# Transformer block: gated convolution, compressed and windowed attention, mixing, MLP, per-layer embedding

A Trainium2 kernel in Tile, and a series of changes to it. Each change is traced through the code, then its result is given.

The kernel runs one block over 256 tokens and a width of 2048. Most fp32 matmul operands are split into a high part written by ScalarE and a low part written by VectorE, and TensorE adds the high and low products in PSUM. `wstat` and `xstat` stream weight chunks through the rotating tags `raw`, `whi` and `wlo`, keep one PSUM bank per output, and hand the finished bank to an evacuation function where one is given; `Seven` replaces part of these products by seven block products. Large tiles share the one-slot tags `X`, `B` and `O`. Tracked accesses order writers and readers, while `after` adds issue order on a single engine.

## The inputs

The reference program's inputs, by name, type and shape:

~~~text
x: float32 [1, 256, 2048]
p: float32 [1, 1, 256, 256]
w_in: float32 [1, 2048, 15408]
conv_w: float32 [1, 3, 2048]
cmp_pe_k: float32 [1, 32, 128]
cmp_w1_k: float32 [1, 4096, 256]
cmp_w2_k: float32 [1, 256, 128]
cmp_pe_v: float32 [1, 32, 128]
cmp_w1_v: float32 [1, 4096, 256]
cmp_w2_v: float32 [1, 256, 128]
w_conv_out: float32 [1, 2048, 2048]
w_attn_out: float32 [1, 2048, 2048]
w_mix_out: float32 [1, 2048, 2048]
ln1_g: float32 [1, 2048]
ln1_b: float32 [1, 2048]
w_mlp_up: float32 [1, 2048, 8192]
w_mlp_down: float32 [1, 8192, 2048]
w_ple: float32 [1, 256, 2048]
w_ple_gate: float32 [1, 2048, 2048]
ln2_g: float32 [1, 2048]
ln2_b: float32 [1, 2048]
rel_bias: float32 [32, 16]
~~~

## The kernel

This version passes the check below. Parts that the changes do not touch are left out, as marked.

~~~python
from contextlib import ExitStack, nullcontext
import numpy as np
import concourse.bass as bass
import concourse.tile as tile
from concourse import mybir
from concourse._compat import with_exitstack
from concourse.masks import make_identity
F32 = mybir.dt.float32
F32R = mybir.dt.float32r
AF = mybir.ActivationFunctionType
ALU = mybir.AluOpType
AX = mybir.AxisListType
P = 128
T = 256
NT = T // P
D = 2048
KT = D // P
DFF = 4 * D
NH, NKV, HD = 16, 4, 128
CMP_LEN, CMP_STRIDE = 32, 16
NCMP = (T - CMP_LEN) // CMP_STRIDE + 1
HID = 2 * HD
NB = 32
PLE = 256
LN_EPS = 1e-5
NEG = -1e30
ALPHA = 2.0 ** 0.25
SCALE = HD ** -0.5
GELU_C = 0.7978845608028654
LOG_STARTS = (16, 23, 32, 46, 64, 91, 128, 182)
C_BG, C_CG, C_HX, C_Q = 0, D, 2 * D, 3 * D
C_KC, C_VC, C_KS, C_VS, C_KW, C_VW = (4 * D + 512 * i for i in range(6))
C_NG = 4 * D + 512 * 6
C_MA = C_NG + 3 * NH
C_MB = C_MA + D
@with_exitstack
def block_kernel(ctx: ExitStack, tc: tile.TileContext, x, p, w_in, conv_w, cmp_pe_k, cmp_w1_k, cmp_w2_k,
# ... lines 38 to 44 left out
    const = ctx.enter_context(tc.tile_pool(name="const", bufs=1))
    big = ctx.enter_context(tc.tile_pool(name="big", bufs=1))
    wp = ctx.enter_context(tc.tile_pool(name="wp", bufs=1))
    dram = ctx.enter_context(tc.tile_pool(name="dram", bufs=1, space=bass.MemoryType.DRAM))
    psum = ctx.enter_context(tc.tile_pool(name="psum", bufs=1, space=bass.MemoryType.PSUM))
    def f32(ap):
        return ap.bitcast(F32)
    def after(ins):
        return tc.issue_after(ins) if ins is not None else nullcontext()
    def split(src, hi, lo):
        last_hi[0] = nc.scalar.activation(hi, src, AF.Copy).ins
        last_lo[0] = nc.vector.tensor_sub(lo, src, f32(hi)).ins
        return last_lo[0]
    last_hi, last_lo, last_whi, last_wlo, last_raw = [None], [None], [None], [None], [None]
    def on_rows(src):
        return src.rearrange("(k p) n -> p k n", p=P)
    def wchunk(src, nk, n, behind=None):
        raw = wp.tile([P, nk, n], F32, tag="raw", name="raw", bufs=4)
        last_raw[0] = nc.sync.dma_start(raw, src).ins
        hi = wp.tile([P, nk, n], F32R, tag="whi", name="whi", bufs=4)
        lo = wp.tile([P, nk, n], F32R, tag="wlo", name="wlo", bufs=3)
        low, high = behind if isinstance(behind, tuple) else (behind, None)
        with after(high):
            last_whi[0] = nc.scalar.activation(hi, raw, AF.Copy).ins
        with after(low):
            last_wlo[0] = nc.vector.tensor_sub(lo, raw, f32(hi)).ins
        return hi, lo
    def wstat(src, c0, mov, evac, r0=0, nk=4, ahead=None, behind=None, ps=None):
        apart = ps is not None
        if not apart:
            ps = [mm([P, 2, T]) for _ in range(2)]
        for k0 in range(0, KT, nk):
            hi, lo = wchunk(on_rows(src[r0 + k0 * P:r0 + (k0 + nk) * P, c0:c0 + 256]), nk, 256,
                            behind(k0 // nk) if behind is not None else None)
            if ahead is not None:
                for kk in range(nk):
                    ahead(k0 + kk)
            def high(kk, f):
                last_mm[0] = nc.tensor.matmul(
                    ps[f].rearrange("p a t -> p (a t)"), hi[:, kk, f * P:(f + 1) * P],
                    mov[:, k0 + kk].rearrange("p a t -> p (a t)"), start=(k0 + kk == 0),
                    stop=(k0 + kk == KT - 1), skip_group_check=True).ins
            def low(kk, f):
                last_mm[0] = nc.tensor.matmul(ps[f][:, 1, :], lo[:, kk, f * P:(f + 1) * P],
                                              mov[:, k0 + kk, 0, :], start=False, stop=False,
                                              skip_group_check=True).ins
            last = k0 + nk == KT
            parts_ = (low, high) if last and ahead is None or ahead is None and k0 // nk % 2 == 1 else (high, low)
            if apart:
                order = [(part, kk, f) for part in parts_ for f in range(2) for kk in range(nk)]
                if last:
                    order.sort(key=lambda o: o[2])
            else:
                order = [(part, kk, f) for part in parts_ for kk in range(nk) for f in range(2)]
            for part, kk, f in order:
                part(kk, f)
            yield
        for f in range(2 if evac is not None else 0):
            evac(f, ps[f][:, 0, :], ps[f][:, 1, :])
    def xstat(src, c0, n, sta, evac, r0=0, nkt=KT, ahead=None, behind=None, ps=None, kt0=0):
        if ps is None:
            ps = [mm([P, n]) for _ in range(NT)]
        for k2 in range(nkt // 2):
            hi, lo = wchunk(on_rows(src[r0 + k2 * 256:r0 + (k2 + 1) * 256, c0:c0 + n]), 2, n,
                            behind(k2) if behind is not None else None)
            for kk in range(2):
                kt = 2 * k2 + kk
                if ahead is not None:
                    ahead(kt)
                for t in range(NT):
                    ts = slice(t * P, (t + 1) * P)
                    nc.tensor.matmul(ps[t], sta[:, kt0 + kt, 0, ts], hi[:, kk, :], start=(kt == 0), stop=False)
                    nc.tensor.matmul(ps[t], sta[:, kt0 + kt, 1, ts], hi[:, kk, :], start=False, stop=False)
                for t in range(NT):
                    ts = slice(t * P, (t + 1) * P)
                    last_mm[0] = nc.tensor.matmul(ps[t], sta[:, kt0 + kt, 0, ts], lo[:, kk, :], start=False,
                                                  stop=(kt == nkt - 1)).ins
            yield
        for t in range(NT):
            evac(t, ps[t])
    last_mm = [None]
    shared = []
    turns_of = {"mm": 0, "sc": 0}
    def psum_tile(shape, kind):
        at = {"mm": (0, 1, 2, 3), "sc": (4, 5), "tp": (6,), "po": (7,)}[kind]
        n = turns_of.get(kind, 0)
        turns_of[kind] = n + 1
        return psum.tile(shape, F32, tag=f"b{at[n % len(at)]}", name=kind)
    def mm(shape):
        if not shared:
            return psum_tile(shape, "mm")
        shared.append(None)
        return bank((len(shared) - 2) % 4)
    def bank(i):
        return psum.tile([P, 512], F32, tag=f"b{(2, 3, 0, 1, 4, 5, 6, 7)[i]}", name="s")
    def run(*gens):
        for g in gens:
            for _ in g:
                pass
    def chain(*gens):
        for g in gens:
            yield from g
    def weave(main, places, side):
        done = 0
        for at, _ in enumerate(main):
            while done < len(places) and places[done] <= at:
                next(side, None)
                done += 1
        run(side)
    def evenly(n_side, n_main):
        return [i * n_main // n_side for i in range(n_side)]
    ident = const.tile([P, P], F32, name="ident")
    make_identity(nc, ident)
    NV = (3 + 2) * KT
    vecT = const.tile([P, NV], F32, name="vecT")
    gate = const.tile([P, NT, 3 * NH], F32, name="gate")
    mhalf = const.tile([P, 1], F32, name="mhalf")
    nc.gpsimd.memset(mhalf, -0.5)
    mhalf1 = const.tile([P, 1], F32, name="mhalf1")
    X = big.tile([P, KT, 2, T], F32R, tag="X", name="xT")
    O1 = big.tile([P, 2, 8 * T], F32, tag="O", name="O1")
    craw = O1[:, 0].rearrange("p (i h t) -> p i h t", i=2, h=NKV)
    turns = ("tp", "sc", "po", "sc")
    def transposed(nat, kt, behind=None):
        if shared:
            tp = bank(5 + kt // 2 % 3).rearrange("p (k t) -> p k t", k=2)
        else:
            tp = psum_tile([P, 2, T], turns[kt // 2 % len(turns)])
        with after(behind):
            for k in range(2):
                for t in range(NT):
                    nc.tensor.transpose(tp[:, k, t * P:(t + 1) * P], nat[:, t, (kt + k) * P:(kt + k + 1) * P],
                                        ident)
        return tp
    def add_to(dst):
        def evac(f, a, b):
            nc.scalar.activation(dst[:, f, :], a, AF.Copy)
            nc.vector.tensor_add(dst[:, f, :], dst[:, f, :], b)
        return evac
    def split_to(pool, put):
        def evac(f, a, b):
            m = pool.tile([P, T], F32, tag="ev", name="ev")
            nc.scalar.activation(m, a, AF.Copy)
            nc.vector.tensor_add(m, m, b)
            split(m, *put(f))
        return evac
    def back(a, first, *dims):
        return bass.AP(tensor=a.tensor, offset=a.offset + first, ap=[list(a.ap[0])] + [list(d) for d in dims])
    att = ctx.enter_context(ExitStack())
    ap = att.enter_context(tc.tile_pool(name="att", bufs=2))
    KN = 4 * P + 16
    AT = {(0, 1): 0, (0, 0): P, (1, 0): 2 * P, (2, 0): 3 * P, (1, 1): 3 * P + 16}
    kT = ap.tile([P, NKV, 2, KN], F32R, name="kT", bufs=1)
    vn = ap.tile([P, 2, NT, 2, 512], F32R, name="vn", bufs=1)
    vst = ap.tile([P, NKV, 2, HD], F32R, name="vst", bufs=1)
    rm = ap.tile([P, 4], F32, name="rm", bufs=1)
    pc = ap.tile([P, NT, 2, 4, 16], F32R, name="pc", bufs=1)
    rd = dram.tile([NH, 384], F32, name="rd")
    with tc.tile_pool(name="front", bufs=1) as fp:
        xnat = big.tile([P, NT, D], F32, tag="B", name="xnat")
        def x_load(kt):
            nc.sync.dma_start(xnat[:, :, kt * P:(kt + 2) * P],
                              x[:, kt * P:(kt + 2) * P].rearrange("(t p) d -> p t d", p=P))
        x_split = []
        def x_turn(kt):
            tp = transposed(xnat, kt, last_mm[0])
            low = split(tp, X[:, kt:kt + 2, 0, :], X[:, kt:kt + 2, 1, :])
            x_split.append((low, last_hi[0]))
        def x_ahead(kt):
            if kt % 2 == 0 and kt + 2 < KT:
                x_load(kt + 2)
                x_turn(kt + 2)
        warm = fp.tile([P, 1], F32, name="warm")
        nc.scalar.activation(warm, mhalf, AF.Copy)
        x_load(0)
        idle = X[:, KT - 1].rearrange("p a t -> p (a t)")
        nc.vector.memset(f32(idle), 0.0)
        for _ in range(3):
            pw = psum_tile([P, 512], "po")
            last_mm[0] = nc.tensor.matmul(pw, idle[:, :P], idle, start=True, stop=True).ins
        x_turn(0)
        run(wstat(w_in, C_KC, X, add_to(craw[:, 0, 0:2]), nk=2, ahead=x_ahead, behind=lambda k: x_split[k]))
        vecs = fp.tile([NV, P], F32, name="vecs")
        nc.gpsimd.dma_start(vecs[:3 * KT, :], conv_w.rearrange("k (c p) -> (k c) p", p=P))
        nc.gpsimd.dma_start(vecs[3 * KT:4 * KT, :], ln1_g.rearrange("o (c p) -> (o c) p", p=P))
        nc.gpsimd.dma_start(vecs[4 * KT:, :], ln1_b.rearrange("o (c p) -> (o c) p", p=P))
        tp = psum_tile([P, NV], "tp")
        with after(last_mm[0]):
            nc.tensor.transpose(tp, vecs, ident[:NV, :NV])
        nc.vector.tensor_copy(vecT, tp)
        tab = fp.tile([NB + 1, NH], F32, name="tab")
        nc.vector.memset(tab, NEG)
        nc.gpsimd.dma_start(tab[:NB, :], rel_bias)
        oh = ap.tile([NB + 1, 384], F32, tag="s1", name="oh")
        nc.gpsimd.dma_start(oh, onehot)
        nc.gpsimd.dma_start(rm, rowmask)
        pr = psum_tile([NH, 384], "sc")
        with after(last_mm[0]):
            nc.tensor.matmul(pr, tab, oh, start=True, stop=True)
        rv = ap.tile([NH, 384], F32, tag="s1", name="rv")
        nc.scalar.activation(rv, pr, AF.Copy)
        nc.gpsimd.dma_start(rd, rv)
        pn = fp.tile([CMP_LEN, 2, HD], F32, name="pn")
        peT = fp.tile([P, 2, CMP_LEN], F32, name="peT")
        tp = psum_tile([P, 2, CMP_LEN], "tp")
        for i, pe in enumerate((cmp_pe_k, cmp_pe_v)):
            nc.gpsimd.dma_start(pn[:, i, :], pe[0])
            with after(last_mm[0]):
                nc.tensor.transpose(tp[:, i, :], pn[:, i, :], ident[:CMP_LEN, :CMP_LEN])
        nc.vector.tensor_copy(peT, tp)
        run(wstat(w_in, C_KC + 256, X, add_to(craw[:, 0, 2:4])))
        nb = NKV * NCMP
        blk = big.tile([P, 2, CMP_LEN, 2, NKV * NCMP], F32R, tag="B", name="blk")
        craw_v = [wstat(w_in, C_VC + 256 * h, X, add_to(craw[:, 1, 2 * h:2 * h + 2])) for h in range(2)]
        def blocks(i):
            r = craw[:, i]
            bk = O1[:, 1, :CMP_LEN * nb].rearrange("p (l h c) -> p l h c", l=CMP_LEN, h=NKV)
            for h in range(NKV):
                view = bass.AP(tensor=r.tensor, offset=r.offset + T * h,
                               ap=[list(r.ap[0]), [1, CMP_LEN], [CMP_STRIDE, NCMP]])
                with after(last_wlo[0]):
                    nc.vector.tensor_tensor(bk[:, :, h, :], view,
                                            peT[:, i, :, None].to_broadcast([P, CMP_LEN, NCMP]), op=ALU.add)
                hs_ = slice(h * NCMP, (h + 1) * NCMP)
                split(bk[:, :, h, :], blk[:, i, :, 0, hs_], blk[:, i, :, 1, hs_])
                yield
        def compress(i, w1, w2):
            w2s = fp.tile([P, 2, HD], F32, tag="w2s", name="w2s")
            nc.gpsimd.dma_start(w2s, w2[0].rearrange("(e p) d -> p e d", p=P))
            ph = psum_tile([2 * nb, HID], "po")
            for l4 in range(CMP_LEN // 4):
                hi, lo = wchunk(on_rows(w1[0][l4 * 512:(l4 + 1) * 512, :]), 4, HID)
                for part in (hi, lo):
                    for k in range(4):
                        l = 4 * l4 + k
                        nc.tensor.matmul(ph, blk[:, i, l].rearrange("p a n -> p (a n)"), part[:, k, :],
                                         start=(part is hi and l == 0), stop=(part is lo and l == CMP_LEN - 1))
                if i == 0 and l4 >= 4:
                    next(blocks_v)
                yield
            hs = fp.tile([2 * nb, HID], F32, tag="hs", name="hs")
            nc.scalar.activation(hs, ph, AF.Copy)
            yield
            tp = psum_tile([P, 2, 2, 64], "tp")
            for e in range(2):
                nc.tensor.transpose(tp[:, e].rearrange("p a n -> p (a n)")[:, :2 * nb],
                                    hs[:, e * P:(e + 1) * P], ident[:2 * nb, :2 * nb])
            both = tp.rearrange("p e a n -> p e (a n)")
            g0 = fp.tile([P, 2, nb], F32, tag="g0", name="g0")
            g1 = fp.tile([P, 2, nb], F32, tag="g1", name="g1")
# ... lines 295 to 311 left out
            else:
                hx = fp.tile([P, 2, NKV, 8, 16], F32, name="hx")
# ... lines 314 to 328 left out
                low0 = fp.tile([P, NKV, HD], F32, name="low0")
# ... lines 330 to 334 left out
        def v_window(lo_cols):
            def evac(t, ps):
                if lo_cols:
                    split(ps, vn[:, 1, t, 0, :280], vn[:, 1, t, 1, :280])
                else:
                    split(ps[:, :232], vn[:, 1, t, 0, 280:], vn[:, 1, t, 1, 280:])
                    nc.scalar.activation(gate[:, t, :], ps[:, 232:], AF.Sigmoid)
            return evac
        def keys(i, h):
            def evac(f, a, b):
                m = ap.tile([P, T], F32, tag="ev", name="ev")
                nc.scalar.activation(m, a, AF.Copy)
                nc.vector.tensor_add(m, m, b)
                k = kT[:, 2 * h + f]
                first, step = AT[i, 0], AT[i, 1] - AT[i, 0]
                split(m.rearrange("p (k t) -> p k t", k=2),
                      *(back(k, n * KN + first, (step, 2), (1, P)) for n in range(2)))
            return evac
# ... lines 353 to 359 left out
    o = big.tile([P, NH, T], F32, tag="O", name="o")
    aT = big.tile([P, KT, 2, T], F32R, tag="B", name="aT")
    def q_block(j, q):
        def put(h):
            return split_to(ap, lambda f: (q[:, 2 * h + f, 0, :], q[:, 2 * h + f, 1, :]))
        return [wstat(w_in, C_Q + j * 512 + 256 * h, X, put(h)) for h in range(2)]
    def conv_block(cp, c):
        cg = cp.tile([P, 2, T], F32, tag="cg", name="cg")
        z = cp.tile([P, 2, T + 2], F32, tag="z", name="z")
        cv = cp.tile([P, 2, T], F32, tag="cv", name="cv")
        def ev_hx(f, a, b):
            nc.vector.memset(z[:, f, 0:2], 0.0)
            nc.scalar.activation(z[:, f, 2:], a, AF.Copy)
            nc.vector.tensor_add(z[:, f, 2:], z[:, f, 2:], b)
            nc.vector.tensor_mul(z[:, f, 2:], z[:, f, 2:], cg[:, f, :])
            w = c + f
            nc.vector.tensor_scalar(cv[:, f, :], z[:, f, 0:T], vecT[:, w:w + 1], None, op0=ALU.mult)
            for k in (1, 2):
                nc.vector.scalar_tensor_tensor(cv[:, f, :], z[:, f, k:k + T], vecT[:, k * KT + w:k * KT + w + 1],
                                               cv[:, f, :], op0=ALU.mult, op1=ALU.add)
        def ev_bg(f, a, b):
            nc.scalar.activation(cg[:, f, :], a, AF.Copy)
            nc.vector.tensor_add(cg[:, f, :], cg[:, f, :], b)
            nc.vector.tensor_mul(cv[:, f, :], cv[:, f, :], cg[:, f, :])
            split(cv[:, f, :], aT[:, c + f, 0, :], aT[:, c + f, 1, :])
# ... lines 385 to 387 left out
    def attend(j, q):
        bias = ap.tile([P, 4, T], F32, tag="bias", name="bias", bufs=1)
        nc.scalar.dma_start(bias, bass.AP(tensor=rd.tensor, offset=rd.offset + 4 * j * 384,
                                          ap=[[1, P], [384, 4], [1, T]]))
        cb = ap.tile([P, NT, 4, 16], F32, tag="cb", name="cb", bufs=1)
# ... lines 393 to 396 left out
        cs = [ap.tile([P, NT, 2, 16], F32, tag="cs", name="cs") for _ in range(2)]
        def scores(g):
            hh = 4 * j + g
            s_all[g] = []
            for t in range(NT):
                s = ap.tile([P, 2, t + 1, P], F32, tag=f"s{t}", name="s")
                m = ap.tile([P, 6], F32, name="m", bufs=4)
# ... lines 404 to 437 left out
        def compressed(pair):
            s, h0 = cs[pair], 12 * j + 6 * pair
            st = ap.tile([P, 2, NT, 2], F32, tag="cst", name="cst", bufs=1)
# ... lines 441 to 453 left out
        def compressed_turn():
            tp = psum_tile([P, NT, P], "tp")
            for t in range(NT):
                nc.tensor.transpose(tp[:, t, :], f32(pc[:, t]).rearrange("p g n c -> p (g n c)"), ident)
            pcT = ap.tile([P, NT, P], F32R, tag="pcT", name="pcT", bufs=1)
            nc.scalar.activation(pcT, tp, AF.Copy)
            return pcT
        def turn(s, t, pT, g):
            tp = psum_tile([P, 2, t + 1, P], "tp")
            for b in range(2):
                for k in range(t + 1):
                    nc.tensor.transpose(tp[:, b, k, :], s[:, b, 1 - k if t and b == 0 else k], ident)
            split(tp, pT[:, 0, :, t:2 * t + 1, g, :], pT[:, 1, :, t:2 * t + 1, g, :])
        def values(pair, pT, pcT):
            po = psum_tile([P, NT, 2, P], "po")
            vs = slice(j * P, (j + 1) * P)
# ... lines 470 to 486 left out
        for g in range(4):
# ... lines 488 to 490 left out
            if g % 2 == 0:
                pT = ap.tile([P, 2, 2, 3, 2, P], F32R, tag="pT", name="pT", bufs=1)
# ... lines 493 to 501 left out
    with tc.tile_pool(name="conv", bufs=1) as cp:
        q = ap.tile([P, 4, 2, T], F32R, tag="q", name="q", bufs=1)
        run(*q_block(0, q))
        for j in range(4):
            dense = conv_block(cp, 4 * j) + conv_block(cp, 4 * j + 2)
            if j < 3:
                nxt = ap.tile([P, 4, 2, T], F32R, tag="q", name="q", bufs=1)
# ... lines 509 to 513 left out
    post = ctx.enter_context(tc.tile_pool(name="post", bufs=2))
    post.tile([P, 320], F32, tag="gap", name="gap", bufs=1)
    late = ctx.enter_context(tc.tile_pool(name="late", bufs=1))
    ya = post.tile([P, NT, D], F32, tag="Y", name="ya", bufs=1)
    def sums_to(m, dst):
        sa = post.tile([P, 4, P], F32, tag="pn", name="sa", bufs=1)
        step = m.ap[1][0]
        nc.vector.tensor_sub(sa[:, 0:2, :], back(m, P, (-P, 2), (1, P)), back(m, step + P, (-step, 2), (1, P)))
        nc.vector.tensor_sub(sa[:, 2, :], sa[:, 0, :], m[:, 0, :P])
        nc.vector.tensor_add(sa[:, 3, :], sa[:, 2, :], m[:, 1, :P])
        split(sa, dst[:, :, 0, :], dst[:, :, 1, :])
    class Seven:
        def __init__(self, rows, c0, mat, raw, t, forms, b, t0, n=8, p0=0):
            self.rows, self.c0, self.mat, self.raw, self.t, self.forms, self.b, self.t0, self.n, self.p0 = (
                rows, c0, mat, raw, t, forms, b, t0, n, p0)
            self.raws, self.ts, self.sums, self.acc, self.onto, self.first = {}, {}, {}, {}, {}, p0
        def load(self, p):
            self.raws[p] = self.raw(p)
            with after(last_raw[0]):
                nc.sync.dma_start(self.raws[p], self.rows[:, p, :, self.c0:self.c0 + 1024])
        def b_forms(self, p):
            b = self.forms[:, self.b(p):self.b(p) + 4]
            split(back(self.raws[p], 0, (1536, 2), (1, 512)), b[:, 0:2], b[:, 2:4])
        def t_sums(self, p):
            r = self.raws[p]
            t13, t24 = (self.ts.setdefault(p, self.t(p)))[:2]
            nc.vector.tensor_tensor(t13, back(r, 0, (1536, 2), (1, 512)),
                                    r[:, 0, None, 512:].to_broadcast([P, 2, 512]), op=ALU.add)
            nc.vector.tensor_add(t24[:, 0], t13[:, 1], r[:, 0, :512])
            nc.vector.tensor_add(t24[:, 1], t24[:, 0], r[:, 1, :512])
        def t_forms(self, p):
            i, t = self.t0, self.ts[p]
            if len(t) == 3:
                split(t[2], self.forms[:, i:i + 4], self.forms[:, i + 4:i + 8])
            else:
                for i, t in zip((i, i + 2), t):
                    split(t, self.forms[:, i:i + 2], self.forms[:, i + 4:i + 6])
        def products(self, p, which):
            b, t0 = self.b(p), self.t0
            for n in which:
# ... lines 554 to 562 left out
                for i, (a, w) in enumerate(((0, hi), (1, hi), (0, lo))):
                    last_mm[0] = nc.tensor.matmul(self.acc[n], first[:, a, :], self.forms[:, w, :],
                                                  start=(p == self.first and i == 0 and n not in self.onto),
                                                  stop=(p == self.n - 1 and i == 2),
                                                  skip_group_check=n in self.onto).ins
        def second(self, own):
            for q in range(self.p0, self.n, 2):
                ps = self.onto.get(2) or (self.acc[1] if own is None else own)
                nk = min(2, self.n - q)
                hi, lo = wchunk(self.rows[:, q:q + nk, 1, self.c0:self.c0 + 512], nk, 512)
                for k in range(nk):
                    for i, (a, w) in enumerate(((0, hi), (1, hi), (0, lo))):
                        last_mm[0] = nc.tensor.matmul(ps, self.mat[:, 2 * (q + k) + 1, a, 0:P], w[:, k, :],
                                                      start=(own is not None and q + k == 0 and i == 0),
                                                      stop=(q + k == self.n - 1 and i == 2),
                                                      skip_group_check=own is None).ins
                yield
    def in_pairs(w):
        return w.rearrange("(q k p) n -> p q k n", k=2, p=P)
    def gate_seven(c_gate, raw):
        return Seven(in_pairs(w_in), c_gate + 1024, X, raw,
                     lambda p: [post.tile([P, 2, 512], F32, tag="m2", name="t") for _ in range(2)], None,
                     lambda p: 0, 4)
    def side(sv, tag):
        def x_sums(p):
            m = post.tile([P, 2, T], F32, tag=tag, name="m", bufs=1 if tag == "pT" else 2)
            nc.vector.tensor_add(m, f32(sv.mat[:, 2 * p:2 * p + 2, 0, :]), f32(sv.mat[:, 2 * p:2 * p + 2, 1, :]))
            sv.sums[p] = sv.forms[:, 12 + p % 2 * 2:14 + p % 2 * 2].rearrange("p a (c b t) -> p (a c) b t", c=2, b=2)
            sums_to(m, sv.sums[p])
        if not sv.raws:
            sv.load(0)
            yield
        for i in range(4 * sv.n + 1):
            p, r = divmod(i, 4)
            if r == 0 and p > 0:
                sv.products(p - 1, (5, 7, 6, 4))
            if p < sv.n:
                if r == 0:
                    x_sums(p)
                    sv.b_forms(p)
                elif r == 1:
                    sv.t_sums(p)
                    if p < sv.n - 1:
                        sv.load(p + 1)
                elif r == 2:
                    sv.t_forms(p)
                else:
                    sv.products(p, (1, 3))
            yield
    def branch(c_gate, w, sta, sv, g, put, after_seven, last_two, close_at, meanwhile=lambda: iter(())):
        sg = {}
        def gate_block(j):
            sg[j] = post.tile([P, NT, 512], F32, tag="sg", name="sg")
            return xstat(w_in, c_gate + j * 512, 512, X,
                         lambda t, ps: nc.scalar.activation(sg[j][:, t, :], ps, AF.Sigmoid), ps=[bank(0), bank(1)])
        def out_block(j, banks, ahead=None):
            return xstat(w, j * 512, 512, sta, lambda t, ps: put(j, t, ps, sg[j][:, t, :]), ps=banks, ahead=ahead)
        sevens = side(sv, "pT")
# ... lines 621 to 626 left out
        u = [post.tile([P, 2, 512], F32, tag="m2", name="u") for _ in range(2)]
# ... lines 628 to 650 left out
        return sg
    def put_a(j, t, ps, sg):
        nc.vector.tensor_mul(ya[:, t, j * 512:(j + 1) * 512], ps, sg)
    seven_a = gate_seven(C_MA, lambda p: late.tile([P, 2, 1024], F32, tag="rs", name="rs", bufs=1))
    seven_a.forms = post.tile([P, 16, 512], F32R, tag="C", name="forms", bufs=1)
# ... lines 656 to 658 left out
    def o_split():
        oT.append(post.tile([P, KT, 2, T], F32R, tag="C", name="oT", bufs=1))
    def o_turn(j, sg):
        def ahead(kt):
            k = kt // 4 if j == 2 else kt // 2
            if (kt % 4 == 0 if j == 2 else kt % 2 == 0) and k < 4:
                c = 2 * k + 8 * (j - 2)
                with after(last_whi[0]), after(last_wlo[0]):
                    split(o[:, c:c + 2, :], oT[0][:, c:c + 2, 0, :], oT[0][:, c:c + 2, 1, :])
        return ahead
    seven_b = gate_seven(C_MB, lambda p: tr[-1][:, p % 2])
    tr = []
    def next_load():
        tr.append(big.tile([P, 2, 2, 1024], F32, tag="O", name="tr"))
        seven_b.load(0)
        yield
    branch(C_MA, w_conv_out, aT, seven_a, ya[:, :, 1024:], put_a, o_split, o_turn, (0, 2, 3, 5, 6), next_load)
    seven_b.forms = big.tile([P, 16, 512], F32R, tag="B", name="forms")
    g_mix = late.tile([P, NT, 1024], F32, tag="rs", name="g", bufs=1)
    mixes = []
    def put_mix(j, t, ps, sg):
        nc.vector.tensor_mul(sg, ps, sg)
        nc.vector.tensor_add(sg, sg, ya[:, t, j * 512:(j + 1) * 512])
    def mix_tile():
        mixes.append(big.tile([P, KT, 2, T], F32R, tag="B", name="mix"))
    def mix_turn(todo):
        def ahead(kt):
            if kt in todo:
                j, nat, k = todo[kt]
                k0 = 4 * j + k
                tp = transposed(nat, k)
                split(tp, mixes[0][:, k0:k0 + 2, 0, :], mixes[0][:, k0:k0 + 2, 1, :])
        return ahead
    def mix_turns(j, sg):
        if j == 2:
            return mix_turn({6: (0, sg[0], 0), 8: (0, sg[0], 2), 10: (1, sg[1], 0), 12: (1, sg[1], 2)})
        return mix_turn({4: (2, sg[2], 0), 8: (2, sg[2], 2)})
    sg = branch(C_MB, w_attn_out, oT[0], seven_b, g_mix, put_mix, mix_tile, mix_turns, (0, 2, 3, 5, 6))
    mix = mixes[0]
    xres = post.tile([P, NT, D], F32, tag="C", name="xres", bufs=1)
    pn = post.tile([P, NT, PLE], F32, name="pn", bufs=1)
    nc.scalar.dma_start(pn, p.rearrange("(t p) d -> p t d", p=P))
    pT = post.tile([P, 2, 2, T], F32R, name="pT", bufs=1)
    tp = transposed(pn, 0)
    split(tp, pT[:, :, 0, :], pT[:, :, 1, :])
    y = post.tile([P, NT, D], F32, tag="Y", name="y", bufs=1)
    stats = post.tile([P, NT, 4, 6], F32, tag="st", name="stats", bufs=1)
    def moments(t, stats):
        mv = post.tile([P, 2], F32, tag="mv", name="mv")
        nc.vector.bn_aggr(mv, stats[:, t].rearrange("p a b -> p (a b)"))
        r = post.tile([P, 1], F32, tag="r", name="r")
        nc.vector.tensor_scalar(r, mv[:, 1:2], LN_EPS, None, op0=ALU.add)
        r2 = post.tile([P, 1], F32, tag="r2", name="r2")
        nc.gpsimd.tensor_tensor(r2, r, mhalf, op=ALU.pow)
        return mv[:, 0:1], r2
    sv_mix = Seven(in_pairs(w_mix_out), 0, mix, lambda p: tr[-1][:, p % 2],
                   lambda p: [post.tile([P, 2, 512], F32, tag="m2", name="t") for _ in range(2)],
                   big.tile([P, 16, 512], F32R, tag="X", name="forms"), lambda p: 0, 4, n=4)
    def mix_block(j, banks, k0=0, ahead=None):
        cs = slice(j * 512, (j + 1) * 512)
        def ev(t, ps):
            if k0:
                nc.vector.tensor_add(y[:, t, cs], y[:, t, cs], ps)
            else:
                nc.vector.scalar_tensor_tensor(y[:, t, cs], xres[:, t, cs], ALPHA, ps, op0=ALU.mult, op1=ALU.add)
            nc.vector.bn_stats(stats[:, t, j, :], y[:, t, cs])
        return xstat(w_mix_out, j * 512, 512, mix, ev, r0=k0 * P, nkt=KT - k0, ps=banks, ahead=ahead, kt0=k0)
    def x_again():
        for i in range(17):
            if i in (1, 5, 9, 13):
                cs = slice((2, 3, 0, 1)[i // 4] * 512, (2, 3, 0, 1)[i // 4] * 512 + 512)
                with after(last_raw[0]):
                    nc.sync.dma_start(xres[:, :, cs], x[:, cs].rearrange("(t p) d -> p t d", p=P))
            yield
    def mix_close():
        a = sv_mix.acc
        u = [post.tile([P, 2, 512], F32, tag="m2", name="u") for _ in range(2)]
# ... lines 736 to 761 left out
    C = post.tile([P, 2, NT * D], F32, tag="C", name="ple_gb", bufs=1)
    ple = C[:, 0].rearrange("p (t d) -> p t d", t=NT)
    gb = C[:, 1].rearrange("p (t d) -> p t d", t=2)
    x1 = big.tile([P, KT, 2, T], F32R, tag="X", name="x1")
    mv1 = post.tile([P, NT, 2], F32, name="mv1", bufs=1)
    r1 = post.tile([P, 2, NT], F32, name="r1", bufs=1)
# ... lines 768 to 772 left out
    def x1_norm(j):
        cs = slice(j * 512, (j + 1) * 512)
        for t in range(NT):
            last = nc.vector.tensor_scalar(y[:, t, cs], y[:, t, cs], mom[t][0], mom[t][1],
                                           op0=ALU.subtract, op1=ALU.mult)
        return last.ins
    x1_lo = []
    def x1_turn(kt0):
        tp = transposed(y, kt0, last_mm[0])
        m = post.tile([P, 2, T], F32, tag="m2", name="m", bufs=2)
        for k in range(2):
            kt = kt0 + k
            g, b = vecT[:, 3 * KT + kt:3 * KT + kt + 1], vecT[:, 4 * KT + kt:4 * KT + kt + 1]
            with after(last_hi[0]):
                nc.scalar.activation(m[:, k, :], tp[:, k, :], AF.Identity, bias=b, scale=g)
        x1_lo.append(split(m, x1[:, kt0:kt0 + 2, 0, :], x1[:, kt0:kt0 + 2, 1, :]))
    def residual(i, j):
        cs = slice(j * 512, (j + 1) * 512)
        for t in range(NT):
            v = y[:, t, cs]
            with after(last_wlo[0]):
                if i == 2:
                    nc.vector.scalar_tensor_tensor(v, v, ALPHA, ple[:, t, cs], op0=ALU.mult, op1=ALU.add)
                else:
                    nc.vector.tensor_tensor(v, v, gb[:, i, cs], op=(ALU.mult, ALU.add)[i])
    def gb_load(dst, i, v):
        with after(last_wlo[0]):
            nc.vector.memset(dst[:, i, 0:1], 0.0)
        nc.gpsimd.dma_start(dst[:, i, :], v.to_broadcast([P, D]))
    def steps_of(*calls):
        for f, *args in calls:
            f(*args)
            yield
    normed = x1_norm(0)
    for j in range(4):
        run(xstat(w_ple, j * 512, 512, pT,
                  lambda t, ps: nc.scalar.activation(ple[:, t, j * 512:(j + 1) * 512], ps, AF.Copy), nkt=2,
                  behind=lambda k2: (None, None, ready, normed)[j]))
        if j == 1:
            x1_norm(1)
# ... lines 813 to 815 left out
    x1_turn(4)
    def x1_ahead(kt):
        if kt % 4 == 0 and kt + 8 < KT:
            with tc.issue_after(x1_lo[kt // 2]):
                x1_norm(kt // 4 + 2)
        if kt % 2 == 0 and kt + 6 < KT:
            x1_turn(kt + 6)
    for j in range(4):
        cs = slice(j * 512, (j + 1) * 512)
        def ev_gate(t, ps):
            sg = post.tile([P, 512], F32, tag="sg", name="sg")
            nc.scalar.activation(sg, ps, AF.Sigmoid)
            nc.vector.tensor_mul(ple[:, t, cs], sg, ple[:, t, cs])
        places, side = (((), ()),
                        ((0, 4), ((gb_load, gb, 0, ln1_g), (gb_load, gb, 1, ln1_b))),
                        ((1, 2, 3, 4, 5, 6), [(residual, 0, i) for i in range(4)] + [(residual, 1, 0), (residual, 1, 1)]),
                        ((1, 2, 3, 4, 6), ((residual, 1, 2), (residual, 1, 3), (residual, 2, 0), (residual, 2, 1),
                                           (residual, 2, 2))))[j]
        weave(xstat(w_ple_gate, j * 512, 512, x1, ev_gate, ahead=x1_ahead if j == 0 else None,
                    behind=(lambda k2: x1_lo[k2 - 1] if k2 else normed) if j == 0 else None),
              places, steps_of(*side))
    residual(2, 3)
    stats2 = post.tile([P, NT, 4, 6], F32, tag="st", name="stats2", bufs=1)
    def finish(t, turned=()):
        mu, rs = moments(t, stats2)
        if turned:
            tp = bank(4)
            nc.tensor.transpose(tp[0:1, 0:P], mu, ident)
            row = post.tile([1, P], F32, name="row", bufs=1)
            nc.scalar.activation(row, tp[0:1, 0:P], AF.Copy, scale=-1.0)
        for c0 in range(0, D, 512):
            v, g, b = y[:, t, c0:c0 + 512], gb2[:, 0, c0:c0 + 512], gb2[:, 1, c0:c0 + 512]
            if c0 // 512 in turned:
                nc.tensor.matmul(turned[c0 // 512], row, gb2[0:1, 0, c0:c0 + 512], start=False, stop=True,
                                 skip_group_check=True)
            else:
                nc.vector.scalar_tensor_tensor(v, v, mu, g, op0=ALU.subtract, op1=ALU.mult)
        for c0 in range(0, D, 512):
            v, b = y[:, t, c0:c0 + 512], gb2[:, 1, c0:c0 + 512]
            w = turned[c0 // 512] if c0 // 512 in turned else v
            halves = ((0, 256, nc.sync), (256, 512, nc.scalar)) if c0 == (1024 if turned else 1536) else ((0, 512, nc.sync),)
            for a0, a1, queue in halves:
                nc.vector.scalar_tensor_tensor(v[:, a0:a1], w[:, a0:a1], rs, b[:, a0:a1], op0=ALU.mult, op1=ALU.add)
                queue.dma_start(out[t * P:(t + 1) * P, c0 + a0:c0 + a1], v[:, a0:a1])
    def up(c, p, banks):
        ps = [b.rearrange("p (a t) -> p a t", a=2) for b in banks]
        yield from wstat(w_mlp_up, c * 2048 + p * 256, x1, None, ps=ps)
        ab = post.tile([P, 2, 2, T], F32, tag="m2", name="ab", bufs=2)
# ... lines 864 to 870 left out
        if p < sv.n:
            if p == 5 and c < 3:
                sv.sums[p] = post.tile([P, 4, 2, P], F32R, tag="pT", name="sums", bufs=1)
            else:
                sv.sums[p] = post.tile([P, 4, 2, P], F32R, tag="sg", name="sums")
            sums_to(m, sv.sums[p])
    def down(c, j, banks, nkt=KT):
        cs = slice(j * 512, (j + 1) * 512)
        def ev(t, ps):
            nc.vector.tensor_add(y[:, t, cs], y[:, t, cs], ps)
            if c == 3:
                nc.vector.bn_stats(stats2[:, t, j, :], y[:, t, cs])
        k0 = sv.n * 2 % KT if j < 2 else 0
        return xstat(w_mlp_down, j * 512, 512, h, ev if nkt == KT else lambda t, ps: None, r0=c * 2048 + k0 * P,
                     nkt=nkt - k0, ps=banks, kt0=k0), ev
    def up_banks(c, p):
        a, b = (0, 1) if p > 1 else ((0, 1), (6, 7))[p] if c == 0 else ((0, 3), (1, 2))[p]
        return [bank(a), bank(b)]
    for c in range(4):
        h = big.tile([P, KT, 2, T], F32R, tag="B", name="h")
        forms = post.tile([P, 16, 512], F32R, tag="C", name="forms", bufs=1)
        tr = big.tile([P, 8, 512], F32, tag="O", name="tr")
        tf = tr[:, 0:4]
        def raw(p):
            if p % 2 == 0:
                return late.tile([P, 2, 1024], F32, tag="rs", name="rs", bufs=1)
            return tr[:, 4:8].rearrange("p (k a) n -> p k (a n)", k=2)
# ... lines 898 to 900 left out
        prep = (sv.b_forms, sv.t_sums, sv.t_forms)
        def quarters(c0):
            return [y[:, t, a:a + 512] for t in range(2) for a in (c0, c0 + 512)]
        def close(a, u, y00, y01, y10, y11):
            u2, u3, u4 = u
            nc.scalar.activation(u2, a[1], AF.Copy)
            for out_, v, w, op in ((y00, y00, a[1], ALU.add), (y01, y01, a[3], ALU.add),
                                   (u2, u2, a[6], ALU.add), (u4, u2, a[5], ALU.subtract),
                                   (u3, u2, a[7], ALU.add), (y11, y11, a[5], ALU.add),
                                   (y10, y10, a[4], ALU.add), (y01, y01, u4, ALU.subtract),
                                   (y10, y10, u3, ALU.add), (y11, y11, u3, ALU.subtract)):
                with after(last_wlo[0]):
                    nc.vector.tensor_tensor(out_, v, w, op=op)
# ... lines 914 to 933 left out
        for i in range(5):
# ... lines 935 to 945 left out
            if i == 3:
                u = [post.tile([P, 2, 512], F32, tag="m2", name="u", bufs=2) for _ in range(2)]
# ... lines 948 to 980 left out
    wh = big.tile([P, KT, 512], F32R, tag="X", name="wh")
    wl = []
    def last_weights():
        raws = []
        def load(k):
            rows = on_rows(w_mlp_down[(3 * KT + k) * P:(3 * KT + k + (4 if k == 0 else 2)) * P, 3 * 512:])
            if k == 0:
                two = late.tile([P, 4, 512], F32, tag="rs", name="rawl", bufs=1)
                raws.extend((two[:, 0:2], two[:, 2:4]))
                raw = two
            else:
                raws.append(post.tile([P, 2, 512], F32, tag="pT", name="rawl", bufs=1) if k == 4 else
                            post.tile([P, 2, 512], F32, tag="sg", name="rawl") if k in (6, 8) else
                            wp.tile([P, 2, 512], F32, tag="raw", name="rawl", bufs=4))
                raw = raws[-1]
            last_raw[0] = nc.sync.dma_start(raw, rows).ins
# ... lines 997 to 1009 left out
    for i in range(8):
        if i == 3:
            sv.products(7, (1, 3, 5, 7, 6, 4))
            wl.append(post.tile([P, KT, 512], F32R, tag="C", name="wl", bufs=1))
# ... lines 1014 to 1016 left out
        if i == 2:
            gb2 = big.tile([P, 2, D], F32, tag="O", name="gb2")
            gb_load(gb2, 0, ln2_g)
            gb_load(gb2, 1, ln2_b)
        if i == 3:
            u = [post.tile([P, 2, 512], F32, tag="m2", name="u", bufs=2) for _ in range(2)]
# ... lines 1023 to 1026 left out
    def block_stats(j, t):
        with after(last_wlo[0]):
            nc.vector.bn_stats(stats2[:, t, j, :], y[:, t, j * 512:(j + 1) * 512])
# ... lines 1030 to 1041 left out
    yg = post.tile([P, 2, 512], F32, tag="m2", name="yg")
# ... lines 1043 to 1074 left out
def _rowmask():
    e = np.zeros((2, 4, 16, 4), np.float32)
    for g in range(2):
        e[g, 0, :, 2 * g] = e[g, 2, :, 2 * g] = e[g, 1, :, 2 * g + 1] = 1.0
    return e.reshape(P, 4)
_INS = ['x', 'p', 'w_in', 'conv_w', 'cmp_pe_k', 'cmp_w1_k', 'cmp_w2_k', 'cmp_pe_v', 'cmp_w1_v', 'cmp_w2_v',
        'w_conv_out', 'w_attn_out', 'w_mix_out', 'ln1_g', 'ln1_b', 'w_mlp_up', 'w_mlp_down', 'w_ple',
        'w_ple_gate', 'ln2_g', 'ln2_b', 'rel_bias']
_OUTS = [((1, 256, 2048), 'float32')]
def kernel(**inputs):
# ... lines 1085 to 1093 left out
    for name, a in given.items():
        arrays[f"in_{name}_dram"] = a
        args.append(nc.dram_tensor(f"in_{name}_dram", a.shape, _mybir.dt.from_np(a.dtype), kind="ExternalInput").ap())
    for i, (shape, dtype) in enumerate(_OUTS):
        dt = _mybir.dt.from_np(np.dtype(dtype))
        args.append(nc.dram_tensor(f"out_{i}_dram", shape, dt, kind="ExternalOutput").ap())
# ... lines 1100 to 1105 left out
~~~

## The check

Each version is built for the chip and then run in the instruction-level simulator with its race detector on. The run must end, and the outputs must be finite and agree with the reference within bounds. A version can fail by a data race (a PSUM bank conflict among them), a semaphore race, a deadlock, NaN or inf, wrong values, a read of memory that it has not written, or a refusal by the build. The simulator fills memory that was never written with NaN and refuses most reads of bytes that still belong to an earlier tile. Tile gives a tile its slot at its first write; tiles of one tag take their slots in the order in which the code first writes them, while other ready work may be reordered; a deadlock over slots is found when the kernel is built.

## Change 1, to the kernel above

~~~diff
--- before.py
+++ after.py
@@ -203,31 +203,89 @@
     with tc.tile_pool(name="front", bufs=1) as fp:
         xnat = big.tile([P, NT, D], F32, tag="B", name="xnat")
         def x_load(kt):
-            nc.sync.dma_start(xnat[:, :, kt * P:(kt + 2) * P],
-                              x[:, kt * P:(kt + 2) * P].rearrange("(t p) d -> p t d", p=P))
+            with after(last_raw[0]):
+                last_raw[0] = nc.sync.dma_start(xnat[:, :, kt * P:(kt + 2) * P],
+                                                x[:, kt * P:(kt + 2) * P].rearrange("(t p) d -> p t d", p=P)).ins
         x_split = []
-        def x_turn(kt):
+        def x_turn(kt, apart):
             tp = transposed(xnat, kt, last_mm[0])
-            low = split(tp, X[:, kt:kt + 2, 0, :], X[:, kt:kt + 2, 1, :])
-            x_split.append((low, last_hi[0]))
-        def x_ahead(kt):
-            if kt % 2 == 0 and kt + 2 < KT:
-                x_load(kt + 2)
-                x_turn(kt + 2)
+            if apart:
+                for k in range(2):
+                    with after(last_lo[0]):
+                        low = split(tp[:, k], X[:, kt + k, 0, :], X[:, kt + k, 1, :])
+                    x_split.append((low, last_hi[0]))
+            else:
+                low = split(tp, X[:, kt:kt + 2, 0, :], X[:, kt:kt + 2, 1, :])
+                x_split.extend([(low, last_hi[0])] * 2)
         warm = fp.tile([P, 1], F32, name="warm")
         nc.scalar.activation(warm, mhalf, AF.Copy)
         x_load(0)
         idle = X[:, KT - 1].rearrange("p a t -> p (a t)")
         nc.vector.memset(f32(idle), 0.0)
-        for _ in range(3):
-            pw = psum_tile([P, 512], "po")
-            last_mm[0] = nc.tensor.matmul(pw, idle[:, :P], idle, start=True, stop=True).ins
-        x_turn(0)
-        run(wstat(w_in, C_KC, X, add_to(craw[:, 0, 0:2]), nk=2, ahead=x_ahead, behind=lambda k: x_split[k]))
+        def idles(n, cols):
+            for _ in range(n):
+                pw = psum_tile([P, 512], "po")
+                with after(last_mm[0]):
+                    last_mm[0] = nc.tensor.matmul(pw[:, :cols], idle[:, :P], idle[:, :cols], start=True, stop=True).ins
+        def on_sync(dst, src):
+            with after(last_raw[0]):
+                last_raw[0] = nc.sync.dma_start(dst, src).ins
+        def piece(k0, nk):
+            raw = wp.tile([P, nk, 512], F32, tag="raw", name="raw", bufs=4)
+            on_sync(raw, on_rows(w_in[k0 * P:(k0 + nk) * P, C_KC:C_KC + 512]))
+            return raw
+        sizes = [1] * 6 + [2] * 5
+        starts = [sum(sizes[:i]) for i in range(len(sizes))]
+        raws = {i: piece(starts[i], 1) for i in range(2)}
+        x_load(2)
+        raws.update({i: piece(starts[i], 1) for i in (2, 3)})
+        x_load(4)
+        idles(3, 512)
+        x_turn(0, True)
+        idles(2, 256)
+        ps = [mm([P, 2, T]) for _ in range(4)]
+        for i, (k0, nk) in enumerate(zip(starts, sizes)):
+            if k0 >= 4 and k0 % 2 == 0 and k0 + 2 < KT:
+                x_load(k0 + 2)
+            raw = raws.pop(i, None)
+            if raw is None:
+                raw = piece(k0, nk)
+            hi = wp.tile([P, nk, 512], F32R, tag="whi", name="whi", bufs=4)
+            lo = wp.tile([P, nk, 512], F32R, tag="wlo", name="wlo", bufs=3)
+            low, high = x_split[k0]
+            with after(high):
+                last_whi[0] = nc.scalar.activation(hi, raw, AF.Copy).ins
+            with after(low):
+                last_wlo[0] = nc.vector.tensor_sub(lo, raw, f32(hi)).ins
+            steps = [(part, kk, f) for part in (0, 1) for kk in range(nk) for f in range(4)]
+            if k0 + nk == KT:
+                steps.sort(key=lambda o: o[2])
+            for n, (part, kk, f) in enumerate(steps):
+                if n == 4 * nk and nk == 2 and k0 + 2 < KT:
+                    x_turn(k0 + 2, False)
+                w, mov = (lo, X[:, k0 + kk, 0]) if part else (hi, X[:, k0 + kk].rearrange("p a t -> p (a t)"))
+                with after(last_mm[0]):
+                    last_mm[0] = nc.tensor.matmul(
+                        ps[f][:, 1, :] if part else ps[f].rearrange("p a t -> p (a t)"), w[:, kk, f * P:(f + 1) * P],
+                        mov, start=(k0 + kk == 0 and not part), stop=(k0 + kk == KT - 1 and part == 1),
+                        skip_group_check=True).ins
+            if nk == 1 and k0 % 2 == 0:
+                x_turn(k0 + 2, k0 == 0)
+            if i == 3:
+                held = last_wlo[0]
+        keep = add_to(craw[:, 0])
+        for f in range(4):
+            keep(f, ps[f][:, 0, :], ps[f][:, 1, :])
+        last_pool = [None]
+        def on_pool(dst, src):
+            with after(last_pool[0]):
+                last_pool[0] = nc.gpsimd.dma_start(dst, src).ins
         vecs = fp.tile([NV, P], F32, name="vecs")
-        nc.gpsimd.dma_start(vecs[:3 * KT, :], conv_w.rearrange("k (c p) -> (k c) p", p=P))
-        nc.gpsimd.dma_start(vecs[3 * KT:4 * KT, :], ln1_g.rearrange("o (c p) -> (o c) p", p=P))
-        nc.gpsimd.dma_start(vecs[4 * KT:, :], ln1_b.rearrange("o (c p) -> (o c) p", p=P))
+        with after(held):
+            nc.vector.memset(vecs[:, 0:1], 0.0)
+        on_pool(vecs[:3 * KT, :], conv_w.rearrange("k (c p) -> (k c) p", p=P))
+        on_pool(vecs[3 * KT:4 * KT, :], ln1_g.rearrange("o (c p) -> (o c) p", p=P))
+        on_pool(vecs[4 * KT:, :], ln1_b.rearrange("o (c p) -> (o c) p", p=P))
         tp = psum_tile([P, NV], "tp")
         with after(last_mm[0]):
             nc.tensor.transpose(tp, vecs, ident[:NV, :NV])
@@ -248,11 +306,10 @@
         peT = fp.tile([P, 2, CMP_LEN], F32, name="peT")
         tp = psum_tile([P, 2, CMP_LEN], "tp")
         for i, pe in enumerate((cmp_pe_k, cmp_pe_v)):
-            nc.gpsimd.dma_start(pn[:, i, :], pe[0])
+            on_pool(pn[:, i, :], pe[0])
             with after(last_mm[0]):
                 nc.tensor.transpose(tp[:, i, :], pn[:, i, :], ident[:CMP_LEN, :CMP_LEN])
         nc.vector.tensor_copy(peT, tp)
-        run(wstat(w_in, C_KC + 256, X, add_to(craw[:, 0, 2:4])))
         nb = NKV * NCMP
         blk = big.tile([P, 2, CMP_LEN, 2, NKV * NCMP], F32R, tag="B", name="blk")
         craw_v = [wstat(w_in, C_VC + 256 * h, X, add_to(craw[:, 1, 2 * h:2 * h + 2])) for h in range(2)]
@@ -270,7 +327,7 @@
                 yield
         def compress(i, w1, w2):
             w2s = fp.tile([P, 2, HD], F32, tag="w2s", name="w2s")
-            nc.gpsimd.dma_start(w2s, w2[0].rearrange("(e p) d -> p e d", p=P))
+            on_pool(w2s, w2[0].rearrange("(e p) d -> p e d", p=P))
             ph = psum_tile([2 * nb, HID], "po")
             for l4 in range(CMP_LEN // 4):
                 hi, lo = wchunk(on_rows(w1[0][l4 * 512:(l4 + 1) * 512, :]), 4, HID)
~~~

The change computes all 512 key columns in one pass over four banks, interleaves `x_load`, `piece` and `x_turn`, drops the second `wstat` run, and orders several Pool loads through `on_pool`. Two things are to be checked: whether every `x_split[k0]` and `X` chunk is produced before its use without a cycle over `raw`, and whether `craw[:, 0]` is complete for all four `f` before `blocks` reads it.

`x_load` runs for 0, 2 and 4 before the loop. `sizes` gives `k0` = 0 to 6, 8, 10, 12, 14, so `k0` = 4, 6, 8, 10, 12 load 6, 8, 10, 12, 14. `x_turn(0, True)` precedes the loop; `k0` = 0, 2, 4 end with turns 2, 4, 6, and 6, 8, 10, 12 hold turns 8, 10, 12, 14. Each turn follows its load and adds two entries, so `x_split[k0]` exists at every use.

Pieces 0 to 3 fill the four `raw` slots. Piece i from 4 on is traced after the `hi` and `lo` of piece i - 4, and `last_raw` ties a load only to an earlier one. Every wait points back in code order, so no cycle closes.

The four `mm` tiles are b0 to b3; the turns use b4 to b7. Each `ps[f]` has one `start`, over all 512 columns at `k0 + kk == 0`, and its `stop` comes last. `keep` then copies and adds for f = 0 to 3, all four heads of `craw[:, 0]`. `blocks` is traced later on the same tile, so its reads wait for these writes.

Verdict: it passes the check.

Result: the version passed the check.

## Change 2, on top of change 1

~~~diff
--- before.py
+++ after.py
@@ -292,10 +292,10 @@
         nc.vector.tensor_copy(vecT, tp)
         tab = fp.tile([NB + 1, NH], F32, name="tab")
         nc.vector.memset(tab, NEG)
-        nc.gpsimd.dma_start(tab[:NB, :], rel_bias)
+        on_pool(tab[:NB, :], rel_bias)
         oh = ap.tile([NB + 1, 384], F32, tag="s1", name="oh")
-        nc.gpsimd.dma_start(oh, onehot)
-        nc.gpsimd.dma_start(rm, rowmask)
+        on_pool(oh, onehot)
+        on_pool(rm, rowmask)
         pr = psum_tile([NH, 384], "sc")
         with after(last_mm[0]):
             nc.tensor.matmul(pr, tab, oh, start=True, stop=True)
@@ -310,6 +310,7 @@
             with after(last_mm[0]):
                 nc.tensor.transpose(tp[:, i, :], pn[:, i, :], ident[:CMP_LEN, :CMP_LEN])
         nc.vector.tensor_copy(peT, tp)
+        run(wstat(w_in, C_KC + 256, X, add_to(craw[:, 0, 2:4])))
         nb = NKV * NCMP
         blk = big.tile([P, 2, CMP_LEN, 2, NKV * NCMP], F32R, tag="B", name="blk")
         craw_v = [wstat(w_in, C_VC + 256 * h, X, add_to(craw[:, 1, 2 * h:2 * h + 2])) for h in range(2)]
~~~

The change puts the loads of `tab`, `oh` and `rm` into the `on_pool` chain and restores the `wstat` run for `C_KC + 256`. Two things are to be checked: whether the lengthened chain can be issued in order without a cycle over slots, and whether the restored run leaves correct values in `craw[:, 0, 2:4]` before `blocks` reads them.

The chain now runs three `vecs` loads, `tab`, `oh`, `rm`, two `pn` loads and the `w2s` loads, which is code order. `vecs` waits for a memset behind `held`, traced inside the loop. `tab` waits for its own memset, `oh` is the first tile of tag `s1` with two slots, and `rm` and `pn` have slots of their own. The store to `rd` is outside the chain; it needs `rv`, hence `tab` and `oh`, and no link waits for it. All waits point back, so the order has no cycle.

The `x_turn` calls have written all 16 chunks of `X`, and `keep` has written all four heads. The restored run takes the fifth and sixth `mm` tiles, b0 and b1, free once `keep` has read `ps[0]` and `ps[1]`. Its columns `C_KC + 256` plus 128f for f = 0, 1 are the loop's f = 2, 3. Chunk 0 puts `high` first, so `start` leads; the last chunk puts `low` first, so `stop` ends it. `add_to` overwrites each head by an activation before adding, so the heads are replaced with sums of the same products, and `blocks` reads after that write.

Verdict: it passes the check.

Result: the version passed the check.

## Change 3, on top of change 2

~~~diff
--- before.py
+++ after.py
@@ -245,11 +245,11 @@
         idles(2, 256)
         ps = [mm([P, 2, T]) for _ in range(4)]
         for i, (k0, nk) in enumerate(zip(starts, sizes)):
-            if k0 >= 4 and k0 % 2 == 0 and k0 + 2 < KT:
-                x_load(k0 + 2)
             raw = raws.pop(i, None)
             if raw is None:
                 raw = piece(k0, nk)
+            if k0 >= 4 and (k0 + nk) % 2 == 0 and k0 + nk < KT:
+                x_load(k0 + nk)
             hi = wp.tile([P, nk, 512], F32R, tag="whi", name="whi", bufs=4)
             lo = wp.tile([P, nk, 512], F32R, tag="wlo", name="wlo", bufs=3)
             low, high = x_split[k0]
~~~

The change issues each `piece` before the `x_load` of its iteration and makes that load depend on `k0 + nk` in place of `k0`. Two things are to be checked: whether the `last_raw` chain, with `piece` ahead of `x_load`, stays free of a cycle over the `raw` slots, and whether every `x_load` comes before the `x_turn` that reads the same columns of `xnat`.

In the loop `last_raw` now passes through `piece` and then `x_load`. Piece i from 4 on takes the `raw` slot of piece i - 4, whose `hi` and `lo` were traced four iterations earlier. For piece 9 that is piece 5, split behind `x_split[5]` from `x_turn(4, False)`, whose columns load before the loop. These waits point back in code order, and no cycle over `raw` forms.

Loads 0, 2 and 4 stand before the loop. At `k0` = 4 with `nk` = 1, `(k0 + nk) % 2 == 0` tests 5 and loads nothing. The same iteration ends under `nk == 1 and k0 % 2 == 0` with `x_turn(6, False)`, which transposes `xnat` columns 768 to 1023. `x_load(6)` is traced one iteration later, at `k0` = 5, and as a later write it waits for those transposes.

`turns[6 // 2 % 4]` is `"sc"`. All four transposes that fill this `sc` tile read columns not yet written, so the whole tile is NaN before `split` takes it. Whatever those bytes hold, they are not yet columns of `x`.

Verdict: it produces NaN or inf.

Result: the version produced NaN or inf.

~~~text
NonfiniteError: sc_209 has 65536 nan elements, 100%
~~~

## Change 4, on top of change 2

~~~diff
--- before.py
+++ after.py
@@ -310,7 +310,6 @@
             with after(last_mm[0]):
                 nc.tensor.transpose(tp[:, i, :], pn[:, i, :], ident[:CMP_LEN, :CMP_LEN])
         nc.vector.tensor_copy(peT, tp)
-        run(wstat(w_in, C_KC + 256, X, add_to(craw[:, 0, 2:4])))
         nb = NKV * NCMP
         blk = big.tile([P, 2, CMP_LEN, 2, NKV * NCMP], F32R, tag="B", name="blk")
         craw_v = [wstat(w_in, C_VC + 256 * h, X, add_to(craw[:, 1, 2 * h:2 * h + 2])) for h in range(2)]
~~~

The change removes the `wstat` run that computes the `C_KC + 256` columns into `craw[:, 0, 2:4]`. Two things are to be checked: whether the four-bank loop and `keep` alone fill `craw[:, 0, 2:4]` before `blocks` reads it, and whether the work that now follows directly, with the `on_pool` chain through `w2s`, can still be ordered without a cycle over slots.

`piece` loads columns `C_KC:C_KC + 512`, and the loop multiplies by `w[:, kk, f * P:(f + 1) * P]` for f = 0 to 3. Each `ps[f]` receives 16 chunks in two parts, 32 matmuls, with one `start` at chunk 0 and one `stop` at chunk 15. `keep = add_to(craw[:, 0])` is called for f = 0 to 3, and f = 2, 3 carry columns `C_KC + 256` to `C_KC + 511`, exactly those of the removed run. `craw[:, 0, 2:4]` is written in full by a copy and an add each, traced before `blocks`, whose reads wait for them.

The chain is three `vecs` loads, `tab`, `oh`, `rm`, two `pn` loads, then the `w2s` loads, all in code order, with `w2s` as its tail. The next `mm` tile is the fifth and takes b0, free after `keep` has read `ps[0]`. The next `wchunk` takes a `raw` slot whose piece was split inside the loop. `blk` takes tag `B` from `xnat`, whose last readers are the transposes of `x_turn(14)` at `k0` = 12. Each wait names earlier code, so no cycle exists.

Verdict: it passes the check.

Result: the version passed the check.

## Change 5, on top of change 2

~~~diff
--- before.py
+++ after.py
@@ -310,7 +310,6 @@
             with after(last_mm[0]):
                 nc.tensor.transpose(tp[:, i, :], pn[:, i, :], ident[:CMP_LEN, :CMP_LEN])
         nc.vector.tensor_copy(peT, tp)
-        run(wstat(w_in, C_KC + 256, X, add_to(craw[:, 0, 2:4])))
         nb = NKV * NCMP
         blk = big.tile([P, 2, CMP_LEN, 2, NKV * NCMP], F32R, tag="B", name="blk")
         craw_v = [wstat(w_in, C_VC + 256 * h, X, add_to(craw[:, 1, 2 * h:2 * h + 2])) for h in range(2)]
@@ -328,7 +327,7 @@
                 yield
         def compress(i, w1, w2):
             w2s = fp.tile([P, 2, HD], F32, tag="w2s", name="w2s")
-            on_pool(w2s, w2[0].rearrange("(e p) d -> p e d", p=P))
+            nc.gpsimd.dma_start(w2s, w2[0].rearrange("(e p) d -> p e d", p=P))
             ph = psum_tile([2 * nb, HID], "po")
             for l4 in range(CMP_LEN // 4):
                 hi, lo = wchunk(on_rows(w1[0][l4 * 512:(l4 + 1) * 512, :]), 4, HID)
~~~

The change removes the `wstat` run for `C_KC + 256` and issues the `w2s` load as a plain `nc.gpsimd.dma_start` outside the `on_pool` chain. Two things are to be checked: whether the `w2s` loads of both `compress` calls and the remaining chain can be scheduled without a cycle over slots, and whether `craw[:, 0, 2:4]` already holds its final values when `blocks` reads it.

Eight links remain in the chain: three for `vecs`, then `tab`, `oh`, `rm` and two for `pn`. All are traced before either `compress` generator is advanced, and `on_pool` ties each only to the link before it. `w2s` has tag `w2s` in `fp`, one slot. The first load finds that slot free and writes a tile that no link touches, so it may be issued anywhere among them. The second load waits for the accesses to the first tile, and no `on_pool` call stands behind it, so its wait holds back no link. Readers depend on the load of their own tile, not on the order of the Pool queue. No cycle over slots arises.

The loop gives each `ps[f]`, f = 0 to 3, all 16 chunks in both parts before `keep` runs. `keep` copies `ps[f][:, 0, :]` into head f and adds `ps[f][:, 1, :]`. Heads 2 and 3 come from columns `C_KC + 256` to `C_KC + 511`, the ones the removed run recomputed. These writes to `craw[:, 0, 2:4]` are traced before `blocks` reads the same bytes, so the reads see final values.

Verdict: it passes the check.

Result: the version passed the check.
